# A change to a kernel

A Trainium2 kernel in raw Bass. Each change is traced through the code before it is run; then its result is given, and at the end why.

## The inputs

From the reference program:

~~~python
D_MODEL = 1024
BATCH = 1
SEQ = 1024
DEPTH = 1
N_META = 16
D_RNN = 1280
LRU_BLOCKS = 10
LRU_BLOCK = D_RNN // LRU_BLOCKS
CONV_WIDTH = 4
LRU_C = 8.0
N_HEADS = 8
HEAD_DIM = 128
KV_RANK = 256
IDX_HEADS = 8
IDX_DIM = 64
TOPK_MAX = 256
Q_BLOCK = 128
D_FF = 4 * D_MODEL
DEEPNORM_ALPHA = (2.0 * DEPTH) ** 0.25
DEEPNORM_BETA = (8.0 * DEPTH) ** -0.25
LN_EPS = 1e-5
NEG_INF = -1e30
IN_SPLITS = (D_RNN, D_RNN, N_HEADS * HEAD_DIM, KV_RANK, IDX_HEADS * IDX_DIM, IDX_DIM, IDX_HEADS, D_MODEL, D_MODEL)
D_IN = sum(IN_SPLITS)
kernel_name = "hybrid_rglru_dsa_gated_deepnorm"
_drawn_inputs = setup_inputs
def setup_inputs(seed: int = 0) -> dict:
    key = jax.random.key(seed)
    ks = jax.random.split(key, 32)
    f32 = jnp.float32
    def nrm(k, shape, scale):
        return jax.random.normal(k, shape, f32) * scale
    u = jax.random.uniform(ks[10], (DEPTH, D_RNN), f32, 0.9, 0.999)
    a0 = u ** (1.0 / LRU_C)
    lam = jnp.log(a0) - jnp.log1p(-a0)
    return {
        "x": nrm(ks[0], (BATCH, SEQ, D_MODEL), 1.0),
        "meta_tokens": nrm(ks[1], (N_META, D_MODEL), 1.0),
        "ln_in_g": 1.0 + nrm(ks[2], (D_MODEL,), 0.02),
        "ln_in_b": nrm(ks[3], (D_MODEL,), 0.02),
        "w_in": nrm(ks[4], (DEPTH, D_MODEL, D_IN), D_MODEL ** -0.5),
        "conv_w": nrm(ks[5], (DEPTH, CONV_WIDTH, D_RNN), CONV_WIDTH ** -0.5),
        "conv_b": nrm(ks[6], (DEPTH, D_RNN), 0.02),
        "w_rg_a": nrm(ks[7], (DEPTH, LRU_BLOCKS, LRU_BLOCK, LRU_BLOCK), LRU_BLOCK ** -0.5),
        "b_rg_a": nrm(ks[8], (DEPTH, D_RNN), 0.02),
        "w_rg_x": nrm(ks[9], (DEPTH, LRU_BLOCKS, LRU_BLOCK, LRU_BLOCK), LRU_BLOCK ** -0.5),
        "b_rg_x": nrm(ks[11], (DEPTH, D_RNN), 0.02),
        "lru_lambda": lam,
        "kv_norm_g": 1.0 + nrm(ks[12], (DEPTH, KV_RANK), 0.02),
        "w_uk": nrm(ks[13], (DEPTH, N_HEADS, KV_RANK, HEAD_DIM), KV_RANK ** -0.5),
        "w_uv": nrm(ks[14], (DEPTH, N_HEADS, KV_RANK, HEAD_DIM), KV_RANK ** -0.5),
        "w_branch_a": nrm(ks[15], (DEPTH, D_RNN, D_MODEL), D_RNN ** -0.5),
        "w_branch_b": nrm(ks[16], (DEPTH, N_HEADS * HEAD_DIM, D_MODEL), (N_HEADS * HEAD_DIM) ** -0.5),
        "w_out": nrm(ks[17], (DEPTH, D_MODEL, D_MODEL), D_MODEL ** -0.5 * DEEPNORM_BETA),
        "ln1_g": 1.0 + nrm(ks[18], (DEPTH, D_MODEL), 0.02),
        "ln1_b": nrm(ks[19], (DEPTH, D_MODEL), 0.02),
        "w_up": nrm(ks[20], (DEPTH, D_MODEL, D_FF), D_MODEL ** -0.5),
        "b_up": nrm(ks[21], (DEPTH, D_FF), 0.02),
        "w_down": nrm(ks[22], (DEPTH, D_FF, D_MODEL), D_FF ** -0.5 * DEEPNORM_BETA),
        "b_down": nrm(ks[23], (DEPTH, D_MODEL), 0.02),
        "ln2_g": 1.0 + nrm(ks[24], (DEPTH, D_MODEL), 0.02),
        "ln2_b": nrm(ks[25], (DEPTH, D_MODEL), 0.02),
    }
def setup_inputs(seed=0):
    import zlib
    import numpy as np
    out = dict(_drawn_inputs(seed))
    spreads = {}
    factors = {'meta_tokens': 3.285,
     'conv_b': 2.818,
     'b_rg_a': 200.0,
     'b_rg_x': 64.0,
     'kv_norm_g': 8.0,
     'ln1_g': 2.785,
     'ln1_b': 2.688,
     'b_up': 4.592,
     'b_down': 19.037,
     'ln2_g': 23.186,
     'ln2_b': 22.849,
     'w_rg_a': 3.266}
    for name, (base, spread) in spreads.items():
        noise = np.random.default_rng([zlib.crc32(name.encode()), seed]).standard_normal(out[name].shape)
        drawn = base * np.exp(spread * noise) if base else spread * noise
        out[name] = __import__('jax').numpy.asarray(drawn.astype(out[name].dtype))
    for name, factor in factors.items():
        out[name] = (out[name] * factor).astype(out[name].dtype)
    return out
~~~

## The kernel

This version passes the check below. Parts that the changes do not touch are left out, as marked.

~~~python
from contextlib import ExitStack
import concourse.bass as bass
from concourse import mybir
F32 = mybir.dt.float32
F32R = mybir.dt.float32r
I32 = mybir.dt.int32
BF16 = mybir.dt.bfloat16
ALU = mybir.AluOpType
ACT = mybir.ActivationFunctionType
AX_X = mybir.AxisListType.X
P = 128
D = 1024
KC = D // P
S = 1024
META = 16
T = S + META
NT = S // P
D_RNN = 1280
NB = D_RNN // P
HEADS = 8
RANK = 256
# ... lines 22 to 29 left out
NEG = -1e30
# ... lines 31 to 34 left out
X_LRU, G_LRU, Q_T, GATE_A, GATE_B = 0, NB, 2 * NB, 2 * NB + KC, 2 * NB + 2 * KC
N_KVQ = RC + IDX_HEADS * IDX_DIM // P + 1
PASSES = ((0, 0), (0, 1), (1, 0))
KEYS = [META + P * (i + 1) for i in range(NT)]
# ... lines 39 to 42 left out
MB_OFF = [sum(KEYS[:i]) for i in range(NT)]
MB_LEN = sum(KEYS)
# ... lines 45 to 47 left out
    out, at = [], 0
# ... lines 49 to 55 left out
def f32(ap):
    return ap.bitcast(F32)
class Kit:
# ... lines 59 to 70 left out
    def sem(self, name):
        self.spent.append(self.nc.alloc_semaphore(name=f"{self.stage}_{name}"))
        return self.spent[-1]
    def block(self):
        return self.ctx.enter_context(self.nc.Block())
# ... lines 76 to 88 left out
def stage_norm(nc, io, hT):
    with Kit(nc, "ln0") as k:
# ... lines 91 to 100 left out
        eps, var, sd, tmp = (k.sb(n, [P, 1]) for n in ("eps", "var", "sd", "tmp"))
# ... lines 102 to 107 left out
        loaded = [k.sem(f"loaded{b}") for b in range(3)]
        stored = [k.sem("stored0"), k.sem("stored1")]
        block = k.block()
# ... lines 111 to 135 left out
        def _(pool):
            pool.memset(ident[:, :], 0.0).then_inc(id0, 1)
            pool.wait_ge(id0, 1)
            pool.affine_select(out=ident[:, :], in_=ident[:, :], compare_op=ALU.not_equal, fill=1.0,
                               base=0, pattern=[[-1, P]], channel_multiplier=1).then_inc(id_ready, 1)
            pool.wait_ge(gain_loaded, 16)
            for t in range(N):
                n, s = rows[t], t % 2
                pool.wait_ge(normed, t + 1)
                pool.tensor_tensor(hn[0:n, s, :], hn[0:n, s, :], gain[0:n, :], ALU.mult).then_inc(gained, 1)
        @block.vector
        def _(dve):
# ... lines 148 to 169 left out
            def split_low(t):
                dve.wait_ge(high, t + 1)
                dve.tensor_tensor(hT[1][:, :, columns(t)], psum_of(t), f32(hT[0][:, :, columns(t)]),
                                  ALU.subtract).then_inc(low, 1)
# ... lines 174 to 184 left out
        def _(pe):
            pe.wait_ge(id_ready, 1)
            for t in range(N):
                pe.wait_ge(h_ready, t + 1)
                if t >= 2:
                    pe.wait_ge(low, t - 1)
                n = rows[t]
                for c in range(KC):
                    last = pe.transpose(psum_of(t)[:, c, :], hn[0:n, t % 2, P * c:P * c + P], ident[0:n, 0:n])
                last.then_inc(transposed, 1)
# ... lines 195 to 218 left out
def stage_project(nc, k, hT, weights, n_tiles, out_of, store_to, extra_vector=None, func_of=lambda t: ACT.Copy):
    raw = k.sb("raw", [P, 2, KC, P])
    w = [k.sb("w_high", [P, 2, KC, P], F32R), k.sb("w_low", [P, 2, KC, P], F32R)]
    ps = k.ps("ps", [P, 2, 3, 512])
    w_loaded = [k.sem("w_loaded0"), k.sem("w_loaded1")]
    w_high = k.sem("w_high_ready")
    w_low = k.sem("w_low_ready")
# ... lines 226 to 228 left out
    block = k.block()
# ... lines 230 to 246 left out
        def _(pool):
            with pool.Fori(0, bodies) as j:
                for s in range(2):
                    pool.wait_ge(evicted, 2 * j + (s + 1))
                    pool.dma_start(store_to(2 * j + s), out_of(s, None)).then_inc(stored[s], 16)
            for s in range(2):
                pool.wait_ge(stored[s], 16 * bodies)
# ... lines 254 to 274 left out
        at = 2
# ... lines 276 to 292 left out
    def _(dve):
        def split_low(t, s):
            dve.wait_ge(w_high, t + 1)
            dve.tensor_tensor(w[1][:, s], raw[:, s], f32(w[0][:, s]), ALU.subtract).then_inc(w_low, 1)
        if extra_vector is None:
            with dve.Fori(0, bodies) as j:
                for s in range(2):
                    split_low(2 * j + s, s)
            if n_tiles % 2:
                split_low(n_tiles - 1, 0)
        else:
            extra_vector(dve, split_low)
# ... lines 305 to 327 left out
def stage_keys(nc, io, kvq, ctok, cT, kT2, widx, qs):
    with Kit(nc, "keys") as k:
# ... lines 330 to 341 left out
        consts, id0, id_ready, eps_ready = (k.sem(x) for x in ("consts", "id0", "id_ready", "eps_ready"))
# ... lines 343 to 345 left out
        q_high, q_low, stacked = k.sem("q_high"), k.sem("q_low"), k.sem("stacked")
        block = k.block()
# ... lines 348 to 353 left out
        def _(sp):
            sp.dma_start(g[:, :], io["kv_norm_g"].partition_broadcast(P)).then_inc(consts, 16)
            for h in range(IDX_HEADS):
                sp.wait_ge(q_low, h + 1)
                sp.dma_start(f32(qs[head_rows(h + 1), h, :]), head_queries(h)).then_inc(stacked, 16)
            sp.wait_ge(stacked, 16 * IDX_HEADS)
        @block.gpsimd
        def _(pool):
            pool.memset(ident[:, :], 0.0).then_inc(id0, 1)
            pool.wait_ge(id0, 1)
            pool.affine_select(out=ident[:, :], in_=ident[:, :], compare_op=ALU.not_equal, fill=1.0,
                               base=0, pattern=[[-1, P]], channel_multiplier=1).then_inc(id_ready, 1)
# ... lines 366 to 414 left out
        def _(dve):
            dve.memset(eps[:, :], EPS).then_inc(eps_ready, 1)
            dve.wait_ge(consts, 16)
            def split_low(j):
                at, n = key_chunk(j)
                dve.wait_ge(tok_high, j + 1)
                dve.tensor_tensor(ctok[1][0:n, j, :], tok[0:n, j % 2, 0:RANK], f32(ctok[0][0:n, j, :]),
                                  ALU.subtract).then_inc(tok_low, 1)
                dve.wait_ge(out_high, j + 1)
                dve.tensor_tensor(cT[1][:, :, at:at + n], ps_out[:, j % 2, 0:RANK].rearrange(
                    "p (c n) -> p c n", c=RC)[:, :, 0:n], f32(cT[0][:, :, at:at + n]), ALU.subtract)
                dve.tensor_tensor(kT2[1][:, at:at + n], ps_out[:, j % 2, RANK:RANK + n], f32(kT2[0][:, at:at + n]),
                                  ALU.subtract).then_inc(out_low, 1)
# ... lines 428 to 453 left out
def stage_indexer(nc, qs, kT2, widx, scores):
    with Kit(nc, "idx") as k:
        relu = k.sb("relu", [P, 2, T])
        ps = k.ps("ps", [P, 2, 3, 512])
        logits, relu_ready, summed, tri = (k.sem(x) for x in ("logits", "relu_ready", "summed", "tri"))
        block = k.block()
        work = [(i, h) for i in range(1, NT) for h in range(IDX_HEADS)]
        @block.scalar
        def _(act):
            for n, (i, h) in enumerate(work):
                act.wait_ge(logits, n + 1)
                if n >= 2:
                    act.wait_ge(summed, n - 1)
                for q, (at, w) in enumerate(pieces(KEYS[i])):
                    last = act.activation(relu[:, n % 2, at:at + w], ps[:, n % 2, q, 0:w], ACT.Relu)
                last.then_inc(relu_ready, 1)
        @block.vector
        def _(dve):
            for n, (i, h) in enumerate(work):
                dve.wait_ge(relu_ready, n + 1)
                if n >= 1:
                    dve.wait_ge(summed, n)
                sc = scores[:, SC_OFF[i]:SC_OFF[i] + KEYS[i]]
                if h == 0:
                    dve.tensor_scalar(sc, relu[:, n % 2, 0:KEYS[i]], widx[:, i, 0:1], None,
                                      ALU.mult).then_inc(summed, 1)
                else:
                    dve.scalar_tensor_tensor(out=sc, in0=relu[:, n % 2, 0:KEYS[i]], scalar=widx[:, i, h:h + 1],
                                             in1=sc, op0=ALU.mult, op1=ALU.add).then_inc(summed, 1)
        @block.gpsimd
        def _(pool):
            for i in range(1, NT):
                pool.wait_ge(summed, IDX_HEADS * i)
                at = SC_OFF[i] + KEYS[i] - P
                pool.affine_select(out=scores[:, at:at + P], in_=scores[:, at:at + P], compare_op=ALU.is_ge,
                                   fill=NEG, base=0, pattern=[[-1, P]], channel_multiplier=1).then_inc(tri, 1)
            pool.wait_ge(tri, NT - 1)
        @block.tensor
        def _(pe):
            for n, (i, h) in enumerate(work):
                if n >= 2:
                    pe.wait_ge(relu_ready, n - 1)
                for part in range(2):
                    for q, (at, w) in enumerate(pieces(KEYS[i])):
                        last = pe.matmul(ps[:, n % 2, q, 0:w], qs[:, h, P * i:P * i + P],
                                         kT2[part][:, at:at + w], start=(part == 0), stop=(part == 1))
                last.then_inc(logits, 1)
# ... lines 501 to 554 left out
def stage_project_select(nc, io, hT, scores, maskb):
    with Kit(nc, "prj") as k:
# ... lines 557 to 561 left out
        def vector_work(dve, split_low):
# ... lines 563 to 565 left out
            with dve.Fori(1, 17) as j:
                for s in range(2):
                    split_low(2 * j + s, s)
                    select_bit(dve, scores, sel, junk)
            for t in range(34, N_PROJ):
                split_low(t, t % 2)
                if t - 33 < NT:
                    select_mask(dve, t - 33, scores, sel, work, maskb)
        stage_project(nc, k, hT, io["w_rest"], N_PROJ,
                      lambda s, t: stage[:, s, :],
# ... lines 576 to 594 stand in the diff
JH = 2
UNITS = [(i, h) for i in range(NT) for h in range(HEADS)]
GU = GROUP * HEADS
def score_pieces(n):
    k = 1 if n <= 512 else 2 if n <= 1024 else 4
    return [(n // k * q, n // k) for q in range(k)]
# ... lines 601 to 604 left out
    at = {4 * v + 6: ("weigh", v) for v in range(len(UNITS) // HG)}
# ... lines 606 to 612 left out
def stage_attention(nc, io, ctok, cT, maskb):
    with Kit(nc, "att") as k:
# ... lines 615 to 617 left out
        wuv = [k.sb("wuv_high", [P, HEADS * RANK], F32R), k.sb("wuv_low", [P, HEADS * RANK], F32R)]
        ident = k.sb("ident", [P, P])
        masked = k.sb("masked", [P, 2, T])
        prob = k.sb("prob", [P, 3, T])
        pT = [k.sb("pT_high", [P, NT + 1, HG, P], F32R), k.sb("pT_low", [P, NT + 1, HG, P], F32R)]
        qraw = k.sb("qraw", [P, JH, GQ])
        q = [k.sb("q_high", [P, JH, GQ], F32R), k.sb("q_low", [P, JH, GQ], F32R)]
        out = k.sb("out", [P, 2, JH, GQ])
        top, bias, total, inv = (k.sb(x, [P, U]) for x in ("top", "bias", "total", "inv"))
        wraw = [m[:, 0:2, :].rearrange("p a n -> p (a n)")[:, 0:HEADS * RANK] for m in (masked, prob)]
# ... lines 628 to 636 stand in the diff
        pairs_of_heads = HEADS // JH
        job_at = attention_jobs()
        jobs = [("absorb", n) for n in range(pairs_of_heads)] + [job_at[u] for u in sorted(job_at)]
        STEPS = max(job_at) + 1
        base = [0]
        for i, h in UNITS:
            base.append(base[-1] + len(transpose_steps(i)))
# ... lines 644 to 677 left out
        def _(sp):
            def load_queries(n):
                g, h = n // pairs_of_heads, JH * (n % pairs_of_heads)
                if n >= 1:
                    sp.wait_ge(q_low, n)
                sp.dma_start(qraw[:, :, :], io["projT"][Q_T + h:Q_T + h + JH, :, META + GQ * g:META + GQ * (g + 1)
                                                        ].rearrange("h p n -> p h n")).then_inc(q_loaded, 16)
            load_queries(0)
            sp.dma_start(wraw[0], io["w_uk"]).then_inc(w_loaded, 16)
            sp.dma_start(wraw[1], io["w_uv"]).then_inc(w_loaded, 16)
            for n in range(1, pairs_of_heads + 1):
                load_queries(n)
            for u in range(STEPS):
# ... lines 691 to 693 left out
                if kind == "expand":
                    g, h = n // pairs_of_heads, JH * (n % pairs_of_heads)
                    sp.wait_ge(expanded, n + 1)
                    sp.dma_start(io["oT"][h:h + JH, :, GQ * g:GQ * (g + 1)].rearrange("h p n -> p h n"),
                                 out[:, n % 2, :, :]).then_inc(stored[n % 2], 16)
            for s in range(2):
                sp.wait_ge(stored[s], 16 * (pairs_of_heads * (NT // GROUP) // 2))
# ... lines 701 to 709 stand in the diff
                i, h = UNITS[u]
                if u % GU == 0:
                    pe.wait_ge(o_low, splits_before(order(("absorb", pairs_of_heads * (u // GU + 1) - 1)) + 1))
                if u >= 1 and (len(score_pieces(KEYS[i])) == 4):
                    pe.wait_ge(mask_added, u)
                elif u >= 2:
                    pe.wait_ge(mask_added, u - 1)
                for r in range(RC):
                    for n_pass, (a, b) in enumerate(PASSES):
                        for c, (at, w) in enumerate(score_pieces(KEYS[i])):
# ... lines 720 to 723 left out
                last.then_inc(scored, 1)
            def turn(u):
                i, h = UNITS[u]
                pe.wait_ge(normed, u + 1)
# ... lines 728 to 735 left out
            def weigh(v):
                i, h = UNITS[HG * v]
                pe.wait_ge(t_low, base[HG * v + HG])
# ... lines 739 to 745 left out
            def absorb(n):
                pe.wait_ge(q_low, n + 1)
# ... lines 748 to 787 left out
        def _(act):
# ... lines 789 to 796 left out
            def finish(job):
# ... lines 798 to 804 left out
                else:
                    for dst, src in results(job, 0):
                        last = act.activation(dst, src, ACT.Copy)
                    last.then_inc(o_high, 1)
# ... lines 809 to 825 left out
            act.wait_ge(w_low, 2)
            for u in range(STEPS):
# ... lines 828 to 831 left out
                if u < U:
                    act.wait_ge(biased, u + 1)
                    if u >= 3:
                        act.wait_ge(turned, base[u - 2])
                    n = KEYS[UNITS[u][0]]
                    act.activation(prob[:, u % 3, 0:n], masked[:, u % 2, 0:n], ACT.Exp, bias=bias[:, u:u + 1],
                                   scale=SCALE, accum_out=total[:, u:u + 1]).then_inc(exped, 1)
# ... lines 839 to 842 left out
        def _(dve):
            def split_weights(n, w):
                dve.wait_ge(w_high, n + 1)
                dve.tensor_tensor(w[1][:, :], wraw[n], f32(w[0][:, :]), ALU.subtract).then_inc(w_low, 1)
            def split_queries(n):
                dve.wait_ge(q_high, n + 1)
                dve.tensor_tensor(q[1][:, :, :], qraw[:, :, :], f32(q[0][:, :, :]), ALU.subtract).then_inc(q_low, 1)
            def finish(job):
                if job[0] != "expand":
                    dve.wait_ge(o_high, splits_before(order(job)) + 1)
                    for (dst, src), (high, _) in zip(results(job, 1), results(job, 0)):
                        last = dve.tensor_tensor(dst, src, f32(high), ALU.subtract)
                    last.then_inc(o_low, 1)
            def turn_low(u):
                for m, pairs in t_evicts(u):
                    dve.wait_ge(t_high, m + 1)
                    for src, rows, js in pairs:
                        last = dve.tensor_tensor(pT[1][rows, js, u % HG, :], src, f32(pT[0][rows, js, u % HG, :]),
                                                 ALU.subtract)
                    last.then_inc(t_low, 1)
            def add_mask(u):
# ... lines 864 to 869 stand in the diff
                dve.tensor_tensor_reduce(
                    masked[:, u % 2, 0:n].rearrange("p (c n) -> p c n", c=len(pc)), scores_at(u),
                    maskb[:, MB_OFF[i]:MB_OFF[i] + n].rearrange("p (c n) -> p c n", c=len(pc)),
                    1.0, 3 * NEG, ALU.add, ALU.max, top[:, u:u + 1]).then_inc(mask_added, 1)
                dve.drain()
                dve.tensor_scalar(bias[:, u:u + 1], top[:, u:u + 1], -SCALE, None, ALU.mult).then_inc(biased, 1)
            def normalise(u):
                n = KEYS[UNITS[u][0]]
                dve.wait_ge(exped, u + 1)
                dve.reciprocal(inv[:, u:u + 1], total[:, u:u + 1])
                dve.drain()
                dve.tensor_scalar(prob[:, u % 3, 0:n], prob[:, u % 3, 0:n], inv[:, u:u + 1], None,
                                  ALU.mult).then_inc(normed, 1)
# ... lines 883 to 905 left out
def stage_recurrent(nc, io):
    with Kit(nc, "lru") as k:
        par = k.sb("par", [P, len(PARAMS), NB])
        rate = k.sb("rate", [P, NB])
        tmp = k.sb("tmp", [P, 6, NB])
        unit = k.sb("unit", [P, NB], I32)
        x = k.sb("x", [P, 2, PAD + T])
        gelu = k.sb("gelu", [P, 2, S])
        conv = k.sb("conv", [P, 2, T])
        xs = [k.sb("x_high", [P, 2, T], F32R), k.sb("x_low", [P, 2, T], F32R)]
        wraw = k.sb("wraw", [P, 2, 2 * P])
        w = [k.sb("w_high", [P, 2, 2 * P], F32R), k.sb("w_low", [P, 2, 2 * P], F32R)]
        r = k.sb("r", [P, T])
        gate = k.sb("gate", [P, T])
        a = k.sb("a", [P, 2, T])
        th = k.sb("th", [P, T])
        square = k.sb("square", [P, T])
        root = k.sb("root", [P, T])
        gated = k.sb("gated", [P, T])
        hid = k.sb("hid", [P, T])
        out = k.sb("out", [P, 2, S])
        ps = k.ps("ps", [P, 2, 3, 512])
        loaded_p, p0, p1, p2, p3 = (k.sem(n) for n in ("loaded_p", "p0", "p1", "p2", "p3"))
        loaded = [k.sem("loaded0"), k.sem("loaded1")]
        gelu_loaded = [k.sem("gelu_loaded0"), k.sem("gelu_loaded1")]
        stored = [k.sem("stored0"), k.sem("stored1")]
        (conv_done, high, low, done_r, r_ready, done_x, gate_ready, acted, folded, root_ready, x_gated,
         input_ready, scanned, outed) = (k.sem(n) for n in (
             "conv_done", "high", "low", "done_r", "r_ready", "done_x", "gate_ready", "acted", "folded",
             "root_ready", "x_gated", "input_ready", "scanned", "outed"))
        oraw = k.sb("oraw", [P, 2, S])
        os_ = [k.sb("o_high", [P, HEADS, S], F32R), k.sb("o_low", [P, HEADS, S], F32R)]
        braw = k.sb("braw", [P, HEADS, P])
        bw = [k.sb("bw_high", [P, 2, HEADS, P], F32R), k.sb("bw_low", [P, 2, HEADS, P], F32R)]
        bgate = k.sb("bgate", [P, 2, S])
        psb = k.ps("psb", [P, 2, 512])
        o_loaded = [k.sem("o_loaded0"), k.sem("o_loaded1")]
        bw_loaded = k.sem("bw_loaded")
        bg_loaded = [k.sem("bg_loaded0"), k.sem("bg_loaded1")]
        b_stored = [k.sem("b_stored0"), k.sem("b_stored1")]
        o_high, o_low, bw_high, bw_low, b_done, b_ready = (k.sem(n) for n in (
            "o_high_ready", "o_low_ready", "bw_high_ready", "bw_low_ready", "b_done", "b_ready"))
        block = k.block()
        def p(name, b):
            return par[:, PARAMS.index(name), bass.ds(b, 1)]
# ... lines 951 to 958 left out
        def before(n, k):
            return type(n) is int and n < k
        def is_last(n):
            return type(n) is int and n == NB - 1
        def before_last(n, k):
            return type(n) is int and n >= NB - 1 - k
        @block.sync
        def _(sp):
            sp.dma_start(par[:, :, :], io["lru_params"]).then_inc(loaded_p, 16)
            def load(b, s):
                if not before(b, 2):
                    sp.wait_ge(low, b - 1)
                sp.dma_start(x[:, s, PAD:PAD + T], io["projT"][bass.ds(b + X_LRU, 1)].rearrange("a p n -> (a p) n")
                             ).then_inc(loaded[s], 16)
                sp.dma_start(wraw[:, s, :], io["w_rg"][bass.ds(b, 1)].rearrange("a p n -> (a p) n")
                             ).then_inc(loaded[s], 16)
            def load_gelu(b, s):
                if not before(b, 2):
                    sp.wait_ge(outed, b - 1)
                sp.dma_start(gelu[:, s, :], io["projT"][bass.ds(b + G_LRU, 1), :, META:T].rearrange(
                    "a p n -> (a p) n")).then_inc(gelu_loaded[s], 16)
            def load_tile_weights(m):
                if not before(m, 1):
                    sp.wait_ge(bw_low, m)
                sp.dma_start(braw[:, :, :], io["w_branch_b"][bass.ds(m, 1)].rearrange("a p c n -> p (a c) n")
                             ).then_inc(bw_loaded, 16)
# ... lines 985 to 994 stand in the diff
                               ).then_inc(stored[s], 16)
            def store_tile(m, s):
                sp.wait_ge(b_ready, m + 1)
                sp.dma_start(io["ybT"][bass.ds(m, 1)].rearrange("a p n -> (a p) n"), bgate[:, s, :]
                               ).then_inc(b_stored[s], 16)
            def step(n, s, i):
                if not before_last(n, 1):
                    load(n + 2, s)
                if not is_last(n):
# ... lines 1004 to 1019 stand in the diff
                sp.wait_ge(b_stored[s], 16 * (KC // 2))
        @block.gpsimd
        def _(pool):
            def step(n, s, i):
                pool.wait_ge(gate_ready, n + 1)
                if not before(n, 1):
                    pool.wait_ge(input_ready, n)
                pool.tensor_tensor(gated[:, :], gate[:, :], conv[:, s, :], ALU.mult).then_inc(x_gated, 1)
            loop(pool, step)
        @block.tensor
        def _(pe):
            def gates(b, s, m, done):
# ... lines 1032 to 1035 left out
                last.then_inc(done, 1)
            def branch(m, s, head_waits):
                for c in range(HEADS):
                    if head_waits:
                        pe.wait_ge(o_low, c + 1)
                    for n_pass, (wa, xb) in enumerate(PASSES):
                        for q in range(2):
                            last = pe.matmul(psb[:, q, :], bw[wa][:, s, c, :], os_[xb][:, c, 512 * q:512 * q + 512],
                                             start=(c == 0 and n_pass == 0), stop=(c == HEADS - 1 and n_pass == 2))
                last.then_inc(b_done, 1)
            def step(n, s, i):
                pe.wait_ge(low, n + 1)
                if not before(n, 1):
                    pe.wait_ge(r_ready, n)
                gates(n, s, 0, done_r)
# ... lines 1051 to 1068 stand in the diff
                    act.wait_ge(done_x, b - 1)
# ... lines 1070 to 1085 stand in the diff
                for q, (at, w_) in enumerate(TOK3):
                    last = act.activation(gate[:, at:at + w_], ps[:, 1, q, 0:w_], ACT.Sigmoid, bias=p("b_x", n))
                last.then_inc(gate_ready, 1)
                act.drain()
                if not before(n, 2):
                    act.wait_ge(scanned, n - 1)
                act.activation(a[:, s, :], r[:, :], ACT.Exp, scale=rate[:, bass.ds(n, 1)])
                act.activation(th[:, :], r[:, :], ACT.Tanh, scale=rate[:, bass.ds(n, 1)])
                act.drain()
# ... lines 1095 to 1109 stand in the diff
            lam = par[:, PARAMS.index("lam"), :]
# ... lines 1111 to 1116 stand in the diff
            dve.wait_ge(p1, 1)
            dve.tensor_scalar(tmp[:, 2, :], tmp[:, 1, :], 1.0, None, ALU.add).then_inc(p2, 1)
            dve.wait_ge(p3, 1)
            dve.tensor_scalar(tmp[:, 4, :], tmp[:, 2, :], -1.0, 1e-30, ALU.add, ALU.max)
            dve.tensor_scalar(unit[:, :], tmp[:, 2, :], 1.0, None, ALU.is_equal)
            dve.drain()
            dve.reciprocal(tmp[:, 2, :], tmp[:, 4, :])
            dve.drain()
            dve.tensor_tensor(tmp[:, 2, :], tmp[:, 2, :], tmp[:, 1, :], ALU.mult)
            dve.drain()
            dve.tensor_tensor(tmp[:, 3, :], tmp[:, 3, :], tmp[:, 2, :], ALU.mult)
            dve.drain()
            dve.copy_predicated(tmp[:, 3, :], unit[:, :], tmp[:, 1, :])
            dve.drain()
            dve.scalar_tensor_tensor(out=tmp[:, 3, :], in0=tmp[:, 5, :], scalar=0.0, in1=tmp[:, 3, :],
                                     op0=ALU.max, op1=ALU.add)
# ... lines 1133 to 1165 stand in the diff
                dve.scalar_tensor_tensor(out=th[:, :], in0=square[:, :], scalar=1.0, in1=th[:, :], op0=ALU.add,
# ... lines 1167 to 1175 stand in the diff
                dve.tensor_tensor(root[:, :], root[:, :], gated[:, :], ALU.mult).then_inc(input_ready, 1)
                dve.wait_ge(input_ready, n + 1)
                dve.tensor_tensor_scan(hid[:, :], a[:, s, :], root[:, :], 0.0, ALU.mult, ALU.add).then_inc(scanned, 1)
                if not before(n, 2):
                    dve.wait_ge(stored[s], 16 * i)
# ... lines 1181 to 1187 stand in the diff
        xraw = k.sb("xraw", [P, 2, S])
        xs = [k.sb("x_high", [P, n_in, S], F32R), k.sb("x_low", [P, n_in, S], F32R)]
        wraw = k.sb("wraw", [P, n_in, P])
        w = [k.sb("w_high", [P, 2, n_in, P], F32R), k.sb("w_low", [P, 2, n_in, P], F32R)]
        gin = k.sb("gin", [P, 2, S])
        other = k.sb("other", [P, S])
        ps = k.ps("ps", [P, 2, 2, 512])
        x_loaded = [k.sem("x_loaded0"), k.sem("x_loaded1")]
        w_loaded, g_loaded, o_loaded = k.sem("w_loaded"), [k.sem("g_loaded0"), k.sem("g_loaded1")], k.sem("o_loaded")
        x_high, x_low, w_high, w_low, done, ready, high, low = (
            k.sem(n) for n in ("x_high_ready", "x_low_ready", "w_high_ready", "w_low_ready", "done",
                               "ready", "high", "low"))
        block = k.block()
        @block.sync
        def _(sp):
            for c in range(n_in):
# ... lines 1204 to 1206 left out
                if c == 1:
                    sp.dma_start(wraw[:, :, :], w_dram[0]).then_inc(w_loaded, 16)
            for m in range(KC):
                if m >= 1:
                    sp.wait_ge(w_low, m)
                    sp.dma_start(wraw[:, :, :], w_dram[m]).then_inc(w_loaded, 16)
                if m >= 2:
                    sp.wait_ge(ready, m - 1)
                sp.dma_start(gin[:, m % 2, :], io["projT"][GATE_A + m, :, META:T]).then_inc(g_loaded[m % 2], 16)
                if m >= 1:
                    sp.wait_ge(o_loaded, 16 * m)
                    sp.wait_ge(low, m)
                sp.dma_start(other[:, :], io["ybT"][m]).then_inc(o_loaded, 16)
        @block.scalar
        def _(act):
            def w_split(m):
                act.wait_ge(w_loaded, 16 * (m + 1))
                if m >= 2:
                    act.wait_ge(done, m - 1)
                act.activation(w[0][:, m % 2], wraw[:, :, :], ACT.Copy).then_inc(w_high, 1)
            for c in range(n_in):
                act.wait_ge(x_loaded[c % 2], 16 * (c // 2 + 1))
                act.activation(xs[0][:, c, :], xraw[:, c % 2, :], ACT.Copy).then_inc(x_high, 1)
                if c == 1:
                    w_split(0)
            for m in range(KC):
# ... lines 1233 to 1235 left out
                act.activation(mixed[0][:, m, :], other[:, :], ACT.Copy).then_inc(high, 1)
        @block.vector
        def _(dve):
            def w_split(m):
                dve.wait_ge(w_high, m + 1)
                dve.tensor_tensor(w[1][:, m % 2], wraw[:, :, :], f32(w[0][:, m % 2]), ALU.subtract).then_inc(w_low, 1)
            for c in range(n_in):
                dve.wait_ge(x_high, c + 1)
                dve.tensor_tensor(xs[1][:, c, :], xraw[:, c % 2, :], f32(xs[0][:, c, :]),
                                  ALU.subtract).then_inc(x_low, 1)
                if c == 1:
                    w_split(0)
            for m in range(KC):
# ... lines 1249 to 1252 left out
                g2 = gin[:, m % 2, :].rearrange("p (b n) -> p b n", b=2)
# ... lines 1254 to 1276 left out
def stage_out(nc, io, mixed, acc):
    with Kit(nc, "out") as k:
        raw = k.sb("raw", [P, 2, D])
        w = [k.sb("w_high", [P, KC, D], F32R), k.sb("w_low", [P, KC, D], F32R)]
# ... lines 1281 to 1286 left out
        eps, var, sd, rs, tmp = (k.sb(n, [P, 1]) for n in ("eps", "var", "sd", "rs", "tmp"))
        ps = k.ps("ps", [P, 2, 2, 512])
        psT = k.ps("psT", [P, 2, 2, 512])
        w_loaded = [k.sem("w_loaded0"), k.sem("w_loaded1")]
# ... lines 1291 to 1295 left out
        block = k.block()
# ... lines 1297 to 1301 left out
        def _(sp):
            for c in range(KC):
                if c >= 2:
                    sp.wait_ge(w_low, c - 1)
                sp.dma_start(raw[:, c % 2, :], io["w_out"][P * c:P * c + P, :]).then_inc(w_loaded[c % 2], 16)
            for dst, name in ((gain, "ln1_g"), (shift, "ln1_b"), (bd, "b_down")):
                sp.dma_start(dst[:, :], io[name].partition_broadcast(P)).then_inc(consts, 16)
            for t in range(NT):
                if t >= 2:
                    sp.wait_ge(x1_ready, t - 1)
                sp.dma_start(hin[:, t % 2, :], io["h_tok"][t]).then_inc(h_loaded[t % 2], 16)
        @block.gpsimd
        def _(pool):
            pool.memset(ident[:, :], 0.0).then_inc(id0, 1)
            pool.wait_ge(id0, 1)
            pool.affine_select(out=ident[:, :], in_=ident[:, :], compare_op=ALU.not_equal, fill=1.0,
                               base=0, pattern=[[-1, P]], channel_multiplier=1).then_inc(id_ready, 1)
# ... lines 1319 to 1333 left out
        def _(dve):
            def split_low(t):
                dve.wait_ge(high, t + 1)
                dve.tensor_tensor(mixed[1][:, :, columns(t)], psum_of(t), f32(mixed[0][:, :, columns(t)]),
                                  ALU.subtract).then_inc(low, 1)
# ... lines 1339 to 1401 left out
def stage_mlp(nc, io, xT, acc):
    with Kit(nc, "mlp") as k:
# ... lines 1404 to 1414 left out
        var, sd, rs, tmp = (k.sb(n, [P, NT]) for n in ("var", "sd", "rs", "tmp"))
# ... lines 1416 to 1425 left out
        block = k.block()
# ... lines 1427 to 1434 left out
        def before(g, n):
            return type(g) is int and g < n
# ... lines 1437 to 1509 left out
        def _(pool):
            pool.wait_ge(ln_loaded, 32)
            for t in range(NT):
                pool.wait_ge(normalised, t + 1)
                pool.tensor_tensor(acc[:, t, :], acc[:, t, :], gain, ALU.mult).then_inc(gained, 1)
        @block.vector
        def _(dve):
# ... lines 1517 to 1531 left out
            def add(g, t):
# ... lines 1533 to 1613 left out
def build_program(nc, io):
    Kit.spent.clear()
    with Kit(nc, "all") as a:
        maskb = a.sb("maskb", [P, MB_LEN], BF16)
# ... lines 1618 to 1681 left out
    arrays, io = {}, {}
    for name, a in layout(inputs).items():
        arrays[f"in_{name}"] = np.ascontiguousarray(a)
        io[name] = nc.dram_tensor(f"in_{name}", a.shape, mybir.dt.from_np(a.dtype), kind="ExternalInput").ap()
    for name, shape in SCRATCH.items():
        io[name] = nc.dram_tensor(f"scratch_{name}", shape, F32, kind="Internal").ap()
# ... lines 1688 to 1691 left out
~~~

## The check

Each version is built for the chip and then run in the instruction-level simulator with its race detector on. The run must end, and the outputs must be finite and agree with the reference within bounds. A version can fail by a data race, a semaphore race, a deadlock, NaN or inf, wrong values, a read of memory that it has not written, or a refusal by the build. The simulator fills memory that was never written with NaN and refuses most reads of bytes that still belong to an earlier tile.

## Change 1, to the kernel above

~~~diff
--- before.py
+++ after.py
@@ -576,19 +576,6 @@
                       lambda t: io["projT"][bass.ds(t, 1)].rearrange("a p n -> (a p) n"),
                       vector_work, lambda t: (ACT.Gelu_apprx_tanh if G_LRU <= t < Q_T else
                                               ACT.Sigmoid if t >= GATE_A else ACT.Copy))
-    with Kit(nc, "tri") as k:
-        done = k.sem("done")
-        zero = k.sem("zero")
-        block = k.block()
-        @block.gpsimd
-        def _(pool):
-            pool.memset(maskb[:, 0:KEYS[0]], 0.0).then_inc(zero, 1)
-            pool.wait_ge(zero, 1)
-            for i in range(NT):
-                at = MB_OFF[i] + KEYS[i] - P
-                pool.affine_select(out=maskb[:, at:at + P], in_=maskb[:, at:at + P], compare_op=ALU.is_ge,
-                                   fill=NEG, base=0, pattern=[[-1, P]], channel_multiplier=1).then_inc(done, 1)
-            pool.wait_ge(done, NT)
 GROUP = 2
 GQ = GROUP * P
 HG = 4
@@ -628,9 +615,9 @@
         ps_s = k.ps("ps_s", [P, 4, 512])
         ps_t = k.ps("ps_t", [P, 2, 4, P])
         ps_o = k.ps("ps_o", [P, RC, HG, P])
-        (id0, id_ready, w_loaded, w_high, w_low, q_loaded, q_high, q_low, scored, mask_added, biased, exped, normed,
+        (id0, id_ready, causal, w_loaded, w_high, w_low, q_loaded, q_high, q_low, scored, mask_added, biased, exped, normed,
          turned, t_high, t_low, job_done, o_high, o_low, expanded) = (k.sem(x) for x in (
-             "id0", "id_ready", "w_loaded", "w_high", "w_low", "q_loaded", "q_high", "q_low", "scored", "mask_added",
+             "id0", "id_ready", "causal", "w_loaded", "w_high", "w_low", "q_loaded", "q_high", "q_low", "scored", "mask_added",
              "biased", "exped", "normed", "turned", "t_high", "t_low", "job_done", "o_high", "o_low", "expanded"))
         stored = [k.sem("stored0"), k.sem("stored1")]
         block = k.block()
@@ -701,9 +688,14 @@
         @block.gpsimd
         def _(pool):
             pool.memset(ident[:, :], 0.0).then_inc(id0, 1)
-            pool.wait_ge(id0, 1)
+            pool.memset(maskb[:, 0:KEYS[0]], 0.0).then_inc(id0, 1)
+            pool.wait_ge(id0, 2)
             pool.affine_select(out=ident[:, :], in_=ident[:, :], compare_op=ALU.not_equal, fill=1.0,
                                base=0, pattern=[[-1, P]], channel_multiplier=1).then_inc(id_ready, 1)
+            for i in range(NT):
+                at = MB_OFF[i] + KEYS[i] - P
+                pool.affine_select(out=maskb[:, at:at + P], in_=maskb[:, at:at + P], compare_op=ALU.is_ge,
+                                   fill=NEG, base=0, pattern=[[-1, P]], channel_multiplier=1).then_inc(causal, 1)
         @block.tensor
         def _(pe):
             def score(u):
@@ -864,6 +856,8 @@
                 i, h = UNITS[u]
                 n = KEYS[i]
                 pc = score_pieces(n)
+                if h == 0:
+                    dve.wait_ge(causal, i + 1)
                 dve.wait_ge(scored, u + 1)
                 if u >= 2:
                     dve.wait_ge(exped, u - 1)
@@ -985,10 +979,11 @@
             load(0, 0)
             load(1, 1)
             load_gelu(0, 0)
-            for c in range(HEADS):
-                if c >= 2:
-                    sp.wait_ge(o_low, c - 1)
-                sp.dma_start(oraw[:, c % 2, :], io["oT"][c]).then_inc(o_loaded[c % 2], 16)
+            def load_heads(half):
+                for c in range(HEADS // 2 * half, HEADS // 2 * (half + 1)):
+                    if c >= 2:
+                        sp.wait_ge(o_low, c - 1)
+                    sp.dma_start(oraw[:, c % 2, :], io["oT"][c]).then_inc(o_loaded[c % 2], 16)
             def store_block(n, s):
                 sp.wait_ge(outed, n + 1)
                 sp.dma_start(io["yaT"][bass.ds(n, 1)].rearrange("a p n -> (a p) n"), out[:, s, :]
@@ -1004,16 +999,19 @@
                     load_gelu(n + 1, 1 - s)
                 if not before(n, 1):
                     store_block(n - 1, 1 - s)
-                if not before_last(n, 1):
-                    load_tile_weights(n)
                 if not (before(n, 1) or is_last(n)):
-                    if not before(n, 3):
-                        sp.wait_ge(b_stored[1 - s], 16 * i - (0 if s else 16))
-                    sp.dma_start(bgate[:, 1 - s, :], io["projT"][bass.ds(n + (GATE_B - 1), 1), :, META:T].rearrange(
-                        "a p n -> (a p) n")).then_inc(bg_loaded[1 - s], 16)
+                    load_tile_weights(n - 1)
                 if not before(n, 2):
-                    store_tile(n - 2, s)
+                    if not before(n, 4):
+                        sp.wait_ge(b_stored[s], 16 * i - 16)
+                    sp.dma_start(bgate[:, s, :], io["projT"][bass.ds(n + (GATE_B - 2), 1), :, META:T].rearrange(
+                        "a p n -> (a p) n")).then_inc(bg_loaded[s], 16)
+                if before(n, 2):
+                    load_heads(n)
+                if not before(n, 3):
+                    store_tile(n - 3, 1 - s)
             loop(sp, step)
+            store_tile(KC - 1, 1)
             store_block(NB - 1, 1)
             for s in range(2):
                 sp.wait_ge(stored[s], 16 * (NB // 2))
@@ -1051,18 +1049,14 @@
                 if not before(n, 1):
                     pe.wait_ge(gate_ready, n)
                 gates(n, s, 1, done_x)
-                if not (before(n, 1) or is_last(n)):
-                    pe.wait_ge(bw_low, n)
-                    if not before(n, 2):
-                        pe.wait_ge(b_ready, n - 1)
-                    branch(n - 1, 1 - s, before(n, 2))
+                if not before(n, 2):
+                    pe.wait_ge(bw_low, n - 1)
+                    if not before(n, 3):
+                        pe.wait_ge(b_ready, n - 2)
+                    branch(n - 2, s, before(n, 3))
             loop(pe, step)
         @block.scalar
         def _(act):
-            act.wait_ge(p0, 1)
-            act.activation(tmp[:, 1, :], tmp[:, 0, :], ACT.Exp).then_inc(p1, 1)
-            act.wait_ge(p2, 1)
-            act.activation(tmp[:, 3, :], tmp[:, 2, :], ACT.Ln).then_inc(p3, 1)
             def prepare(b, s):
                 act.wait_ge(conv_done, b + 1)
                 if not before(b, 2):
@@ -1070,16 +1064,16 @@
                 act.activation(xs[0][:, s, :], conv[:, s, :], ACT.Copy)
                 act.activation(w[0][:, s, :], wraw[:, s, :], ACT.Copy).then_inc(high, 1)
             prepare(0, 0)
+            act.wait_ge(p0, 1)
+            act.activation(tmp[:, 1, :], tmp[:, 0, :], ACT.Exp).then_inc(p1, 1)
+            act.wait_ge(p2, 1)
+            act.activation(tmp[:, 3, :], tmp[:, 2, :], ACT.Ln).then_inc(p3, 1)
             def step(n, s, i):
                 act.drain()
                 act.wait_ge(done_r, n + 1)
                 for q, (at, w_) in enumerate(TOK3):
                     last = act.activation(r[:, at:at + w_], ps[:, 0, q, 0:w_], ACT.Sigmoid, bias=p("b_a", n))
                 last.then_inc(r_ready, 1)
-                if before(n, 1):
-                    for c in range(HEADS):
-                        act.wait_ge(o_loaded[c % 2], 16 * (c // 2 + 1))
-                        act.activation(os_[0][:, c, :], oraw[:, c % 2, :], ACT.Copy).then_inc(o_high, 1)
                 act.wait_ge(done_x, n + 1)
                 if not before(n, 1):
                     act.wait_ge(x_gated, n)
@@ -1095,15 +1089,19 @@
                 act.activation(square[:, :], a[:, s, :], ACT.Square).then_inc(acted, 1)
                 if not is_last(n):
                     prepare(n + 1, 1 - s)
-                if not before_last(n, 1):
-                    act.wait_ge(bw_loaded, 16 * n + 16)
-                    if not before(n, 2):
-                        act.wait_ge(b_done, n - 1)
-                    act.activation(bw[0][:, s], braw[:, :, :], ACT.Copy).then_inc(bw_high, 1)
+                if not (before(n, 1) or is_last(n)):
+                    act.wait_ge(bw_loaded, 16 * n)
+                    if not before(n, 3):
+                        act.wait_ge(b_done, n - 2)
+                    act.activation(bw[0][:, 1 - s], braw[:, :, :], ACT.Copy).then_inc(bw_high, 1)
                 act.wait_ge(folded, n + 1)
                 if not before(n, 1):
                     act.wait_ge(scanned, n)
                 act.activation(root[:, :], th[:, :], ACT.Sqrt, scale=-1.0).then_inc(root_ready, 1)
+                if before(n, 2):
+                    for c in range(HEADS // 2 * n, HEADS // 2 * (n + 1)):
+                        act.wait_ge(o_loaded[c % 2], 16 * (c // 2 + 1))
+                        act.activation(os_[0][:, c, :], oraw[:, c % 2, :], ACT.Copy).then_inc(o_high, 1)
             loop(act, step)
         @block.vector
         def _(dve):
@@ -1111,6 +1109,22 @@
             for s in range(2):
                 dve.memset(x[:, s, 0:PAD], 0.0)
             dve.wait_ge(loaded_p, 16)
+            def prepare(b, s, trips):
+                dve.wait_ge(loaded[s], 32 * trips)
+                if not before(b, 2):
+                    dve.wait_ge(x_gated, b - 1)
+                dve.tensor_scalar(conv[:, s, :], x[:, s, 0:T], p("conv0", b), p("conv_b", b), ALU.mult, ALU.add)
+                for t in range(1, 4):
+                    dve.drain()
+                    last = dve.scalar_tensor_tensor(out=conv[:, s, :], in0=x[:, s, t:t + T], scalar=p(f"conv{t}", b),
+                                                    in1=conv[:, s, :], op0=ALU.mult, op1=ALU.add)
+                last.then_inc(conv_done, 1)
+            def split_low(b, s):
+                dve.wait_ge(high, b + 1)
+                dve.tensor_tensor(xs[1][:, s, :], conv[:, s, :], f32(xs[0][:, s, :]), ALU.subtract)
+                dve.tensor_tensor(w[1][:, s, :], wraw[:, s, :], f32(w[0][:, s, :]), ALU.subtract).then_inc(low, 1)
+            prepare(0, 0, 1)
+            split_low(0, 0)
             dve.tensor_scalar(tmp[:, 5, :], lam, -1.0, None, ALU.mult)
             dve.drain()
             dve.tensor_tensor(tmp[:, 0, :], tmp[:, 5, :], lam, ALU.min).then_inc(p0, 1)
@@ -1133,33 +1147,14 @@
             dve.drain()
             dve.tensor_scalar(rate[:, :], tmp[:, 3, :], -8.0, None, ALU.mult)
             dve.drain()
-            def prepare(b, s, trips):
-                dve.wait_ge(loaded[s], 32 * trips)
-                if not before(b, 2):
-                    dve.wait_ge(x_gated, b - 1)
-                dve.tensor_scalar(conv[:, s, :], x[:, s, 0:T], p("conv0", b), p("conv_b", b), ALU.mult, ALU.add)
-                for t in range(1, 4):
-                    dve.drain()
-                    last = dve.scalar_tensor_tensor(out=conv[:, s, :], in0=x[:, s, t:t + T], scalar=p(f"conv{t}", b),
-                                                    in1=conv[:, s, :], op0=ALU.mult, op1=ALU.add)
-                last.then_inc(conv_done, 1)
-            def split_low(b, s):
-                dve.wait_ge(high, b + 1)
-                dve.tensor_tensor(xs[1][:, s, :], conv[:, s, :], f32(xs[0][:, s, :]), ALU.subtract)
-                dve.tensor_tensor(w[1][:, s, :], wraw[:, s, :], f32(w[0][:, s, :]), ALU.subtract).then_inc(low, 1)
-            prepare(0, 0, 1)
-            split_low(0, 0)
+            def gate_tile(m, s, trips):
+                dve.wait_ge(bg_loaded[s], 16 * trips)
+                dve.wait_ge(b_done, m + 1)
+                g2 = bgate[:, s, :].rearrange("p (b n) -> p b n", b=2)
+                dve.tensor_tensor(g2, psb[:, :, :], g2, ALU.mult).then_inc(b_ready, 1)
             def step(n, s, i):
-                if before(n, 1):
-                    for c in range(HEADS):
-                        dve.wait_ge(o_high, c + 1)
-                        dve.tensor_tensor(os_[1][:, c, :], oraw[:, c % 2, :], f32(os_[0][:, c, :]),
-                                          ALU.subtract).then_inc(o_low, 1)
-                if not before(n, 2):
-                    dve.wait_ge(bg_loaded[s], 16 * i)
-                    dve.wait_ge(b_done, n - 1)
-                    g2 = bgate[:, s, :].rearrange("p (b n) -> p b n", b=2)
-                    dve.tensor_tensor(g2, psb[:, :, :], g2, ALU.mult).then_inc(b_ready, 1)
+                if not before(n, 3):
+                    gate_tile(n - 3, 1 - s, i - 1 + s)
                 if not is_last(n):
                     prepare(n + 1, 1 - s, i + 1 + s)
                 dve.wait_ge(acted, n + 1)
@@ -1167,9 +1162,9 @@
                                          op1=ALU.mult).then_inc(folded, 1)
                 if not is_last(n):
                     split_low(n + 1, 1 - s)
-                if not before_last(n, 1):
-                    dve.wait_ge(bw_high, n + 1)
-                    dve.tensor_tensor(bw[1][:, s], braw[:, :, :], f32(bw[0][:, s]), ALU.subtract
+                if not (before(n, 1) or is_last(n)):
+                    dve.wait_ge(bw_high, n)
+                    dve.tensor_tensor(bw[1][:, 1 - s], braw[:, :, :], f32(bw[0][:, 1 - s]), ALU.subtract
                                       ).then_inc(bw_low, 1)
                 dve.wait_ge(x_gated, n + 1)
                 dve.wait_ge(root_ready, n + 1)
@@ -1181,7 +1176,13 @@
                 dve.wait_ge(scanned, n + 1)
                 dve.wait_ge(gelu_loaded[s], 16 * i + 16)
                 dve.tensor_tensor(out[:, s, :], hid[:, META:T], gelu[:, s, :], ALU.mult).then_inc(outed, 1)
+                if before(n, 2):
+                    for c in range(HEADS // 2 * n, HEADS // 2 * (n + 1)):
+                        dve.wait_ge(o_high, c + 1)
+                        dve.tensor_tensor(os_[1][:, c, :], oraw[:, c % 2, :], f32(os_[0][:, c, :]),
+                                          ALU.subtract).then_inc(o_low, 1)
             loop(dve, step)
+            gate_tile(KC - 1, 1, KC // 2)
 def stage_branch(nc, io, mixed):
     with Kit(nc, "bra") as k:
         n_in, x_dram, w_dram = NB, io["yaT"], io["w_branch_a"]
~~~

### Trace

1. The hunks in diff order.
- The `tri` block goes, with its memset and eight `affine_select` writes of `maskb`.
- Attention gains semaphore `causal`. Its Pool block takes over that work, and `id0` is awaited at 2.
- `add_mask` waits `causal` at h == 0.
- Recurrent SP: head loads are split over n = 0 and 1; `braw` loads, `bgate` loads and `store_tile` move one step later; a tail `store_tile(KC - 1, 1)` is added.
- PE: `branch` moves from n-1 to n-2.
- ACT: `prepare(0, 0)` goes ahead of the p0..p3 exchange; the `bw` split and the `os_` copies move.
- DVE: `prepare(0, 0, 1)` and `split_low(0, 0)` go ahead of the `tmp`/`rate` chain; `gate_tile` is introduced with a tail call; the `bw` and `os_` low splits move.

2. Causal mask. `memset(maskb[:, 0:KEYS[0]])` covers 144 columns, and `pool.wait_ge(id0, 2)` needs both memsets. The `affine_select` for i = 0 touches columns 16..143. For i = 7 it touches the last 128 columns of segment 7. The segments are disjoint. DVE reads segment i only after `wait_ge(causal, i + 1)`, first at u = 8i. Pool waits on no other engine for this. The operands are SBUF BF16, as in the removed block. The mask move closes.

3. `bgate` slots. Tile m = n-2 loads into slot s at n = 2..9. At n = 4 the wait is `b_stored[0]` >= 16, met by tile 0's store at n = 3. At n = 9 it is `b_stored[1]` >= 48, met by tiles 1, 3 and 5, with tile 5 stored at n = 8. `gate_tile(n - 3, 1 - s, i - 1 + s)` gives: n = 3, tile 0, slot 0, trips 1; n = 4, tile 1, slot 1, trips 1; n = 5, tile 2, slot 0, trips 2. The tail is tile 7, slot 1, trips 4. The counts agree.

4. `bw` and `psb`. ACT at step n writes slot 1-s for tile n-1, n = 1..8, and waits `bw_loaded` >= 16n. From n = 3 it also waits `b_done` >= n-2, which is the end of tile n-3 in that same slot. PE at step n reads slot s for tile n-2 after `bw_low` >= n-1. `psb` is rewritten only after `b_ready` >= n-2. At n = 9 PE needs `bw_low` 8 and `b_ready` 7, and DVE supplies the latter at the start of step 9. The slots agree.

5. Can the head loads deadlock? SP at n = 0 stops at c = 3 for `o_low` >= 2. DVE reaches the head splits at the end of step 0, needing `loaded[1]` and `gelu_loaded[0]`, both issued earlier. At n = 1 `load_tile_weights(0)` precedes `load_heads(1)`, so ACT gets `bw_loaded` 16 and DVE gets `bw_high` 1. `load(2, 0)` was issued at n = 0, so `loaded[0]` reaches 64. SP at c = 7 needs `o_low` 6, which DVE produces at the end of step 1. No cycle appears.

6. The new guards `before(n, 3)` and `head_waits = before(n, 3)` need n = 2 to be a Python int. The definition of `loop` is left out, so this is not settled by the print. With n = 2 inside a `Fori`, `store_tile(-1, 1)` would be issued; with it peeled, the guards work. The point is left unused.

7. What did the moved `prepare(0, 0, 1)` pass on DVE? The new order is `dve.memset(x[:, s, 0:PAD], 0.0)` for s = 0 and 1, `dve.wait_ge(loaded_p, 16)`, `dve.wait_ge(loaded[0], 32)`, then `dve.tensor_scalar(conv[:, 0, :], x[:, 0, 0:T], ...)`. The read includes columns 0..PAD-1. Both waits count DMAs that SP starts without waiting for DVE, so neither covers the memset. The memset has no increment, and no `dve.drain()` stands between. The Trainium skill's VectorE page says the pipeline flush does not make a same-engine read-after-write safe. It measured that one intervening instruction removes the stale read, and the memset of s = 1 does intervene, so the value may be right. That measurement is no semaphore or drain ordering. Formerly the drains of the `tmp` chain stood between these accesses; this pair is now unordered.

8. Who orders `rate`? The last write is `dve.tensor_scalar(rate[:, :], tmp[:, 3, :], -8.0, ...)`, followed by `dve.drain()`. ACT reads it in step 0: `act.activation(a[:, s, :], r[:, :], ACT.Exp, scale=rate[:, bass.ds(n, 1)])`. Formerly DVE ran `prepare(0, 0, 1)` after `rate`, so ACT's `wait_ge(conv_done, 1)` carried the order. Now `conv_done` 1 precedes the whole chain.

9. Do other ACT waits before that read cover it?
- `p0` 1 and `p2` 1 are incremented before `rate` is written; after `p3`, DVE still runs the reciprocal, multiplies, `copy_predicated`, add and scale.
- `done_r` 1 comes from PE after `low` 1, which is `split_low(0, 0)`, ahead of the chain.
- `done_x` 1 comes from PE after `r_ready` or `gate_ready`, both ACT's own, or after none at n = 0.
- At n = 0 the `x_gated` and `scanned` waits are skipped. `conv_done` 2 is waited in `prepare(1, 1)`, after the Exp and Tanh reads.

No path leads from the `rate` write to the read. A drain on DVE signals nothing to ACT. This is a cross-engine read-after-write with no order in the program.

10. Would the value be wrong? After `p3` DVE has about ten operations on [P, 10] operands. ACT after `p3` waits for gates and runs six Sigmoid pieces over r and gate, about 2080 elements. The write will probably land first, so finite correct values are likely. The missing order remains on every schedule.

11. Weighing. The mask, the slots and the head loads hold; the peeling in `loop` is unseen. Two accesses lost their ordering: the `x` padding read on DVE, and ACT's read of `rate`. The second rests on no same-engine subtlety. The race detector should report a data race in the recurrent stage, with the `x` padding pair met first if same-queue hazards are tracked, otherwise `rate`. A read of an unwritten `rate` is possible but less likely, given the timing.

Verdict before the run: it fails with a data race (chance of passing: 4 in 100).

### Result

The version failed with a data race.

~~~text
RaceCondition: Single-core race (core 0)
READ(lru_x) without proper synchronization with prior op WRITE(lru_x) which is DVE instruction #1295, but this READ is only synchronized with DVE instructions through #1294.
Prior Instruction I-8098 : DVE Memset out=[dt.float32@lru_x_set:[[2086, 128], [1, 3]]] mode=Const constant=0 
Current Instruction I-8102 : DVE TensorScalarPtr wait:S[lru_loaded0]>=32 out=[dt.float32@lru_conv_set:[[2080, 128], [1, 1040]]] in=[dt.float32@lru_x_set:[[2086, 128], [1, 1040]], dt.float32@lru_par_set:[[80, 128], [1, 1]], dt.float32@lru_par_set+40:[[80, 128], [1, 1]]] op0=AluOpType.mult reverse0=False op1=AluOpType.add reverse1=False apply_transpose=False is_tensor_scalar_addr=False is_scalar_tensor_tensor=False is_tensor_tensor_scan=False negate_second_output=False 
~~~

## Trying a fix

Step 7 found it: DVE #1295 is the `lru_x` memset, unordered before I-8102's read, synchronized only through #1294. A drain before `prepare(0, 0, 1)` cures it. Step 9's unordered `rate` read also needs a signal: a second `p2` increment, awaited by ACT.

~~~diff
--- before.py
+++ after.py
@@ -1069,4 +1069,5 @@
             act.wait_ge(p2, 1)
             act.activation(tmp[:, 3, :], tmp[:, 2, :], ACT.Ln).then_inc(p3, 1)
+            act.wait_ge(p2, 2)
             def step(n, s, i):
                 act.drain()
@@ -1124,4 +1125,5 @@
                 dve.tensor_tensor(xs[1][:, s, :], conv[:, s, :], f32(xs[0][:, s, :]), ALU.subtract)
                 dve.tensor_tensor(w[1][:, s, :], wraw[:, s, :], f32(w[0][:, s, :]), ALU.subtract).then_inc(low, 1)
+            dve.drain()
             prepare(0, 0, 1)
             split_low(0, 0)
@@ -1146,5 +1148,5 @@
                                      op0=ALU.max, op1=ALU.add)
             dve.drain()
-            dve.tensor_scalar(rate[:, :], tmp[:, 3, :], -8.0, None, ALU.mult)
+            dve.tensor_scalar(rate[:, :], tmp[:, 3, :], -8.0, None, ALU.mult).then_inc(p2, 1)
             dve.drain()
             def gate_tile(m, s, trips):
~~~

The drain completes both padding memsets before the convolution reads them. `p2` reaches 2 only with the `rate` write, and its second increment follows DVE's wait on `p3`, hence ACT's wait for 1. After `p3` the chain needs nothing from ACT, so no deadlock arises. The remaining risk is the peeling in the left-out `loop`: a symbolic n = 2 would defeat `before(n, 3)`. The printed counts agree, so a pass is likely. Chance of passing: 85 in 100.

The patched version passed the check.

The run confirms that the patched version passes; it was not run on a chip. The drain and the second `p2` increment are real orderings, so the patch cures both races, though no run tested the `p2` hunk alone. `act.wait_ge(p2, 2)` before `loop(act, step)` also orders the first Sigmoids after the `rate` write, which this race does not need; it could stand before the Exp at n = 0.

## Why change 1 failed

The deciding rule is in the message: queue order alone does not order a DVE write before a later DVE read. In the passing kernel `prepare(0, 0, 1)` came after the `tmp` and `rate` chain, whose `dve.drain()` calls stood in between.

On a chip harm is unlikely for the padding pair. The Trainium skill's VectorE page measured stale same-engine reads that one intervening DVE operation removed, and the slot 1 memset intervenes. That measurement covers other instruction pairs (not run for this one).

The `rate` race was not reported in the failing run. Its rule is that a read on another engine needs a path of waits from an increment that the completed write comes before, either the write's own or one on an instruction ordered after it, and a DVE drain signals nothing to ACT. A chip could be harmed there if DVE ran late (not run).

The trace in hindsight. Step 7 decided it. Steps 8 and 9 found the `rate` race as well; the failing run stopped before it, and the pass of the patched version does not test it alone. Step 10's "about ten operations" is loose: the printed lines after `p3` hold eight up to and including the `rate` write, drains aside. The slots and counts of steps 3 and 4 hold. Step 6 rested on the left-out `loop`; the patched version keeps the same guards and passes, so its doubt about n = 2 is settled.

To carry over. When a block of work is moved ahead of a setup chain on one engine, list the drains and increments it used to follow, and check each buffer written before the chain (here the `x` padding) and each cross-engine reader that relied on the moved block's increment (here `rate` through `conv_done`).
